# A change to a kernel

A Trainium2 kernel in Tile for eight cores. Each change is traced through the code before it is run; then its result is given, and at the end why.

## The inputs

From the reference program:

~~~python
D_MODEL = 1024
BATCH = 1
SEQ = 256
DEPTH = 1
GRID_W = 64
CTX_LEN = 256
HEAD_DIM = 64
KV_HEADS = 2
A_HEADS = 8
B_HEADS = 8
GROUP = A_HEADS // KV_HEADS
Q_BLOCK = 128
WINDOW = 128
BAND = Q_BLOCK + 2 * WINDOW
ROPE_HALF = HEAD_DIM // 2
ROPE_THETA = 10000.0
N_EXPERTS = 32
TOP_K = 4
D_EXPERT = D_MODEL
SWIGLU_ALPHA = 1.702
SWIGLU_LIMIT = 7.0
RMS_EPS = 1e-6
ATTN_SCALE = HEAD_DIM ** -0.5
NEG_INF = -1e30
KV_W = KV_HEADS * HEAD_DIM
Q_A = A_HEADS * HEAD_DIM
Q_B = B_HEADS * HEAD_DIM
KV_COLS = 4 * KV_W
IN_COLS = KV_COLS + Q_A + Q_B + 2 * D_MODEL
kernel_name = 'hybrid_gated_gqa_window_moe_dit_block'
_drawn_inputs = setup_float32
def setup_float32(seed: int = 0) -> dict:
    key = jax.random.key(0)
    ks = jax.random.split(key, 22)
    L, D = DEPTH, D_MODEL
    def nrm(k, shape, scale):
        return jax.random.normal(k, shape, jnp.float32) * scale
    return {
        'x': nrm(ks[0], (BATCH, SEQ, D), 1.0),
        'c': nrm(ks[1], (BATCH, D), 1.0),
        'ctx': nrm(ks[2], (BATCH, CTX_LEN, D), 1.0),
        'c_ctx': nrm(ks[3], (D,), 1.0),
        'w_mod': nrm(ks[4], (L, D, 6 * D), 0.5 * D ** -0.5),
        'b_mod': nrm(ks[5], (L, 6 * D), 0.01),
        'norm1_g': 1.0 + nrm(ks[6], (L, D), 0.02),
        'norm2_g': 1.0 + nrm(ks[7], (L, D), 0.02),
        'w_in': nrm(ks[8], (L, D, IN_COLS), D ** -0.5),
        'q_norm_g': 1.0 + nrm(ks[9], (L, HEAD_DIM), 0.02),
        'k_norm_g': 1.0 + nrm(ks[10], (L, HEAD_DIM), 0.02),
        'sink': nrm(ks[11], (L, B_HEADS), 0.5),
        'w_br_a': nrm(ks[12], (L, Q_A, D), Q_A ** -0.5),
        'w_br_b': nrm(ks[13], (L, Q_B, D), Q_B ** -0.5),
        'w_o': nrm(ks[14], (L, D, D), D ** -0.5),
        'w_router': nrm(ks[15], (L, D, N_EXPERTS), D ** -0.5),
        'b_router': nrm(ks[16], (L, N_EXPERTS), 0.01),
        'w_e1': nrm(ks[17], (L, N_EXPERTS, D, 2 * D_EXPERT), D ** -0.5),
        'b_e1': nrm(ks[18], (L, N_EXPERTS, 2 * D_EXPERT), 0.01),
        'w_e2': nrm(ks[19], (L, N_EXPERTS, D_EXPERT, D), D_EXPERT ** -0.5),
        'b_e2': nrm(ks[20], (L, N_EXPERTS, D), 0.01),
        'final_g': 1.0 + nrm(ks[21], (D,), 0.02),
    }
def setup_float32(seed=0):
    import zlib
    import numpy as np
    out = dict(_drawn_inputs(seed))
    spreads = {}
    factors = {'ctx': 2.775,
     'b_mod': 3.109,
     'norm1_g': 8.0,
     'norm2_g': 3.688,
     'q_norm_g': 8.0,
     'k_norm_g': 8.0,
     'sink': 8.0,
     'b_router': 4.85,
     'b_e1': 23.485,
     'b_e2': 64.0,
     'final_g': 7.346}
    for name, (base, spread) in spreads.items():
        noise = np.random.default_rng([zlib.crc32(name.encode()), seed]).standard_normal(out[name].shape)
        drawn = base * np.exp(spread * noise) if base else spread * noise
        out[name] = __import__('jax').numpy.asarray(drawn.astype(out[name].dtype))
    for name, factor in factors.items():
        out[name] = (out[name] * factor).astype(out[name].dtype)
    return out
def setup_inputs():
    return {k: jnp.asarray(v).astype(jnp.bfloat16) for k, v in setup_float32(0).items()}
~~~

## The kernel

This version passes the check below. Parts that the changes do not touch are left out, as marked.

~~~python
import numpy as np
import concourse.bass as bass
import concourse.tile as tile
from concourse import mybir
BF = mybir.dt.bfloat16
F32 = mybir.dt.float32
HF = mybir.dt.float16
AF = mybir.ActivationFunctionType
ALU = mybir.AluOpType
AX = mybir.AxisListType
CAPS = (18, 28, 37, 42)
AHEAD = 900
C = 64
NPBF = mybir.dt.np(BF) if hasattr(mybir.dt, "np") else None
def input_shard_spec():
    s = ("core_a", "core_b", "hbm")
    return {
        "w_mod": (None, None, s),
        "b_mod": (None, s),
        "sink": (None, s),
        "w_br_a": (None, None, s),
        "w_br_b": (None, None, s),
        "w_o": (None, s, None),
        "w_e1": (None, s, None, None),
        "b_e1": (None, s, None),
        "w_e2": (None, s, None, None),
    }
def _bf16(a):
    import ml_dtypes
    return np.ascontiguousarray(np.asarray(a, np.float32).astype(ml_dtypes.bfloat16))
def _constants():
    i = np.arange(128)
    ident = np.eye(128)
    upper = (i[:, None] < i[None, :]).astype(np.float32)
    blk = (i[:, None] // 4 == i[None, :] // 4).astype(np.float32)
    m0 = np.where(i[None, :] > i[:, None], -1e30, 0.0)
    m1 = np.where(i[None, :] < i[:, None], -1e30, 0.0)
    iota1 = np.tile(np.arange(1, C + 1), (128, 1))
    sel = np.zeros((128, 128))
    for q in range(4):
        sel[q, q::4] = 1.0
    cb = np.concatenate([upper, m0, m1, iota1, sel, blk], axis=1)
    inv = 10000.0 ** (-(np.arange(16, dtype=np.float64) * 2.0 / 32))
    tok = np.arange(256)
    ang = np.concatenate([(tok // 64)[:, None] * inv, (tok % 64)[:, None] * inv], axis=1)
    cos, sin = np.cos(ang), np.sin(ang)
    ct = np.zeros((256, 64))
    st = np.zeros((256, 64))
    for h in range(2):
        ct[:, 32 * h : 32 * h + 16] = ct[:, 32 * h + 16 : 32 * h + 32] = cos[:, 16 * h : 16 * h + 16]
        st[:, 32 * h : 32 * h + 16] = -sin[:, 16 * h : 16 * h + 16]
        st[:, 32 * h + 16 : 32 * h + 32] = sin[:, 16 * h : 16 * h + 16]
    cr = np.concatenate([ct[:128], ct[128:], st[:128], st[128:]], axis=1)
    return _bf16(ident), _bf16(cb), np.ascontiguousarray(cr.astype(np.float32))
def kernel(tc, ins, outs):
    nc = tc.nc
    G = [list(range(8))]
    V, S, T, P, SY = nc.vector, nc.scalar, nc.tensor, nc.gpsimd, nc.sync
    ET = mybir.EngineType
# ... lines 60 to 63 left out
    pid = SY.partition_id()
# ... lines 65 to 68 left out
    ):
        n_ps = [0]
        def ps(shape=(128, 512), dt=F32):
            n_ps[0] += 1
            return pp.tile(list(shape), dt, name=f"ps{n_ps[0]}", tag="ps")
        def t_(shape, dt, name, tag=None, bufs=1):
            return cp.tile(list(shape), dt, name=name, tag=tag or name, bufs=bufs)
        W1B, W2B = 11, 12
        def big(shape, name, dt=BF):
            return wp.tile(list(shape), dt, name=name, tag="w1", bufs=W1B)
        def mid(shape, name, dt=BF):
            return wp.tile(list(shape), dt, name=name, tag="w2", bufs=W2B)
        mhalf = t_([128, 4], F32, "mhalf")
        V.memset(mhalf[:], -0.5)
        def rsq(out, in_, eps):
            P.tensor_scalar(out, in_, eps, None, op0=ALU.add)
            P.tensor_tensor(out, out, mhalf[:, 0 : out.shape[-1]], op=ALU.pow)
        modC = t_([128, 8, 12], F32, "modC")
        yAll = t_([128, 8, 256], HF, "yAll")
        oRcv = t_([128, 8, 256], HF, "oRcv")
        h2All = t_([128, 2, 1024], BF, "h2All")
        cwRcv = t_([128, 2, 4], F32, "cwRcv")
        mRcv, fRcv = yAll, h2All[:].rearrange("p t (r n) -> p (t r) n", r=4)
        rc = [modC, yAll, oRcv, h2All, cwRcv]
        with tc.collective(replica_groups=G, shared_outs=[r[:] for r in rc], sems=7) as cc, \
             nc.allow_non_contiguous_dma("small column loads"), \
             tc.manual_schedule(engines={ET.PE, ET.Activation, ET.DVE, ET.Pool, ET.SP}):
            s_mod, s_y, s_o, s_h2, s_cw, s_m, s_f = cc.sems
            flight = []
            def ld(out, in_, kb=0):
                i_ = SY.dma_start(out=out, in_=in_)
                ahead = 0
                for j_, b in reversed(flight):
                    if ahead >= AHEAD:
                        tc.add_manual_dep(i_.ins, j_.ins.name, mybir.DependencyInfo(mybir.DependencyClass.Sync, mybir.DependencyReason.DATA), reason="bounded queue")
                        break
                    ahead += b
                if kb:
                    flight.append((i_, kb))
                return i_
            crow = t_([16, 128], BF, "crow")
            ld(crow[0:8], ins["c"][0, :].rearrange("(t p) -> t p", p=128))
# ... lines 111 to 131 left out
            n1r = t_([8, 128], BF, "n1r")
            ld(n1r[:], ins["norm1_g"][0].rearrange("(t p) -> t p", p=128))
            cr = t_(list(cr_np.shape), F32, "cr")
            ld(cr[:], cr_d[:, :], 128)
            ropeC = cr[:, 0:128].rearrange("p (t d) -> p t d", t=2)
            ropeS = cr[:, 128:256].rearrange("p (t d) -> p t d", t=2)
            gqk = t_([128, 2, 64], BF, "gqk")
            ld(gqk[:, 0], ins["q_norm_g"][:, :].to_broadcast([128, 64]))
            ld(gqk[:, 1], ins["k_norm_g"][:, :].to_broadcast([128, 64]))
            win = big([128, 8, 384], "win")
            wing = mid([128, 8, 256], "wing")
            xn = big([128, 4, 1024], "xn", HF)
            hT = big([128, 8, 512], "hT", HF)
            oP = mid([128, 2, 1024], "oP", HF)
            w_in = ins["w_in"][0].rearrange("(t p) n -> p t n", p=128)
            kvh = pid // 4
            cols = [
                (128, 64, kvh * 64), (192, 64, 256 + kvh * 64),
                (0, 64, 512 + pid * 64), (64, 64, 1024 + pid * 64),
                (256, 64, 128 + kvh * 64), (320, 64, 384 + kvh * 64),
            ]
            for o, n, src in cols:
                ld(win[:, :, o : o + n], w_in[:, :, bass.ds(src, n)], 240)
            blk_ = t_([128, 128], F32, "blk")
            idf_ = t_([128, 128], F32, "idf")
            ones_ = t_([128, 128], BF, "ones")
            blk, idf, ones = blk_[:], idf_[:], ones_[:]
            ld(cb[:], cb_d[:, :], 180)
            for g in range(2):
                ld(wing[:, :, 128 * g : 128 * g + 128], w_in[:, :, bass.ds(1536 + 1024 * g + pid * 128, 128)], 480)
                if g == 0:
                    snk = t_([128, 1], BF, "snk")
                    ld(snk[:], ins["sink"][:, :].to_broadcast([128, 1]))
            wbr = t_([128, 8, 128], BF, "wbr")
            ld(wbr[0:64], ins["w_br_a"][0].rearrange("(j p) n -> p j n", p=64), 240)
            ngb = t_([4, 2, 256], BF, "ngb")
            ld(ngb[:, 0], ins["norm2_g"][0].rearrange("(q n) -> q n", q=4))
            ld(wbr[64:128], ins["w_br_b"][0].rearrange("(j p) n -> p j n", p=64), 240)
            ld(ngb[:, 1], ins["final_g"][:].rearrange("(q n) -> q n", q=4))
            wo = t_([128, 1024], BF, "wo")
            ld(wo[:], ins["w_o"][0], 256)
            xloc = t_([128, 256], BF, "xloc")
            ld(xloc[:], ins["x"][0][bass.ds(pid * 32, 32), :].rearrange("a (q n) -> (a q) n", q=4))
            wrb = t_([128, 8, 32], BF, "wrb")
            ld(wrb[:], ins["w_router"][0].rearrange("(b p) e -> p b e", p=128), 150)
            w1t, w2t = {}, {}
            todo = []
            late = []
            for pr in range(2):
                for c in range(4):
                    todo += [(k, 2 * pr + n, c, h) for k in (1, 2) for n in range(2) for h in range(4 if k == 1 else 2)]
            fed = [0]
            gates = []
            def feed(upto=10**6):
                while todo and fed[0] < upto:
                    kd, e, c, h = todo[0]
                    if h == 0:
                        if free[kd] == 0:
                            return
                        free[kd] -= 1
                        (w1t if kd == 1 else w2t)[e, c] = big([128, 8, 512], f"w1_{e}_{c}") if kd == 1 else mid([128, 2, 1024], f"w2_{e}_{c}")
                    todo.pop(0)
                    if kd == 1:
                        i_ = ld(w1t[e, c][:, 2 * h : 2 * h + 2], ins["w_e1"][0, e].rearrange("(t p) n -> p t n", p=128)[:, 2 * h : 2 * h + 2, c * 512 : c * 512 + 512], 256)
                    else:
                        i_ = ld(w2t[e, c][:, h], ins["w_e2"][0, e, c * 256 + 128 * h : c * 256 + 128 * h + 128], 256)
                    for g in gates:
                        tc.add_manual_dep(i_.ins, g.ins.name, mybir.DependencyInfo(mybir.DependencyClass.Sync, mybir.DependencyReason.DATA), reason="behind the exchange")
                    gates.clear()
                    fed[0] += 1
                    if late:
                        late.pop(0)()
            def release(kd, n):
                free[kd] += n
                feed(cap[0])
            cap = [0]
            def gate(inst, upto):
                gates.append(inst)
                cap[0] = upto
                feed(upto)
# ... lines 212 to 221 left out
            def warm(n):
                wps = ps()
                for _ in range(n):
                    T.matmul(wps[:], lhsT=ident, rhs=wsrc[0], start=True, stop=True)
# ... lines 226 to 242 left out
            def stats(j):
                S.activation(junk[:], xs[:, j], AF.Square, accum_out=ss[:, j : j + 1])
                V.scalar_tensor_tensor(junk2[:], xs[:, j + 1], 1.0, xs[:, j + 1], op0=ALU.mult, op1=ALU.mult, accum_out=ss[:, j + 1 : j + 2])
                rsq(rs[:, j : j + 2], ss[:, j : j + 2], 1024e-6)
            def normed(j):
                for i in (j, j + 1):
                    V.tensor_scalar(xn[:, i], xs[:, i], rs[:, i : i + 1], 32.0, op0=ALU.mult, op1=ALU.mult)
# ... lines 250 to 260 left out
            i_ = cc.remote_dma_broadcast_einops(modC[:], modL[:], remote_sem=s_mod, repeat="R p f -> S p R f")
            cc.wait_inc(s_mod, i_, acquire=[modC[:]])
            release(1, 1)
            release(2, 1)
# ... lines 265 to 270 left out
            def rope_tables():
                P.tensor_copy(gall[:], gqk[:])
                for b in range(2):
                    P.tensor_copy(rv[:, :, b, :], gv[:, :, 1 - b, :])
                for i in range(2):
                    for tab, src, g in ((Ct, ropeC, gall), (St, ropeS, grot)):
                        P.tensor_tensor(tab[:, i, :, 0], g[:], src[:, i].unsqueeze(1).to_broadcast([128, 2, 64]), op=ALU.mult)
                        S.copy(tab[:, i, :, 1], src[:, i].unsqueeze(1).to_broadcast([128, 2, 64]))
# ... lines 279 to 321 left out
            def proj(i):
                pj = ps([128, 256])
                lo = 0 if i < 2 else 128
                for k in (0, 4, 1, 5, 2, 6, 3, 7):
                    T.matmul(pj[:, lo:256], lhsT=hT[:, k, i * 128 : i * 128 + 128], rhs=win[:, k, lo:256], start=(k == 0), stop=(k == 7))
                for n, h in enumerate((0, 2) if i < 2 else (2,)):
                    S.activation(jk[:], pj[:, h * 64 : h * 64 + 64], AF.Square, accum_out=ssh[:, i, n : n + 1])
                nh = 2 if i < 2 else 1
                rsq(rsh[:, i, 0:nh], ssh[:, i, 0:nh], 64e-6)
                return pj
# ... lines 332 to 347 left out
            def ctxk(i, pj):
                yb = ybs[i]
                t1 = t_([128, 64], F32, f"ck{i}", "ck", 2)
                V.tensor_scalar(t1[:], pj[:, 128:192], rsh[:, i, 0:1], 8.0, op0=ALU.mult, op1=ALU.mult)
                V.tensor_tensor(yb[:, 128:192], t1[:], gall[:, 1], op=ALU.mult)
                S.copy(yb[:, 192:256], pj[:, 192:256])
                T.transpose(ptt[:, 256 + i * 128 : 256 + i * 128 + 128], yb[:, 128:256], identh[:])
# ... lines 355 to 386 left out
            def sm_max(i, b):
                mx = t_([128, 1], F32, f"mx{i}{b}")
                nm = nms[i, b] = t_([128, 1], F32, f"nm{i}{b}")
                V.reduce_max(mx[:], pss[i, b][:], axis=AX.X)
                if b == 1:
                    V.scalar_tensor_tensor(mx[:], mx[:], 0.125, sk[:], op0=ALU.mult, op1=ALU.max)
                V.tensor_scalar(nm[:], mx[:], -0.125 if b == 0 else -1.0, None, op0=ALU.mult)
            def sm_exp(i, b):
                pe = pes[i, b] = t_([128, 512], HF, f"pe{i}{b}", "pe", 4)
                sm = sms[i, b] = t_([128, 1], F32, f"sm{i}{b}")
                S.activation(pe[:], pss[i, b][:], AF.Exp, scale=0.125, bias=nms[i, b][:], accum_out=sm[:])
                if b == 1:
                    es = t_([128, 1], F32, f"es{i}")
                    S.activation(es[:], sk[:], AF.Exp, bias=nms[i, b][:])
                    sms[i, 2] = es
            py, pz = ps([128, 256]), ps([128, 256])
            def sm_t(i, b, eng):
                ppt = ps([128, 512], HF)
                for j in range(4):
                    T.transpose(ppt[:, j * 128 : j * 128 + 128], pes[i, b][:, j * 128 : j * 128 + 128], identh[:])
                pT = pTs[i, b] = t_([128, 512], HF, f"pT{i}{b}", "pT", 3)
                eng(pT[:], ppt[:])
            ris = {}
            def sm_ri(i, b):
                sm = sms[i, b]
                if b == 1:
                    V.tensor_tensor(sm[:], sm[:], sms[i, 2][:], op=ALU.add)
                ri = ris[i, b] = t_([128, 1], F32, f"ri{i}{b}")
                V.reciprocal(ri[:], sm[:])
            def sm_z(i, b):
                T.matmul(pz[64 * b : 64 * b + 64, i * 128 : i * 128 + 128], lhsT=ris[i, b][:].to_broadcast([128, 64]), rhs=idf, start=True, stop=True)
            def sm_pv(i, b):
                sl = slice(64 * b, 64 * b + 64)
                for j in range(4):
                    T.matmul(py[sl, i * 128 : i * 128 + 128], lhsT=vv[:, j, sl], rhs=pTs[i, b][:, j * 128 : j * 128 + 128], start=(j == 0), stop=(j == 3))
            rows = t_([128, 6, 256], F32, "rows")
            bcs = []
            for v in range(4):
                if v % 2 == 0:
                    bc2 = t_([128, 2, 2, 128], F32, f"bc{v}", "gbb", 2)
                bc = bc2[:, v % 2]
                bcs.append(bc)
                for b in range(2):
                    P.tensor_copy(bc[:, b].rearrange("p (t q) -> p t q", q=4), mcv[:, 0, 8 * (v + 2) + b : 8 * (v + 2) + b + 7 : 2].unsqueeze(1).to_broadcast([128, 32, 4]))
            def row_mm(v):
                pr_ = ps([128, 2, 128])
                for b in range(2):
                    T.matmul(pr_[:, b], lhsT=bcs[v][:, b], rhs=idf, start=True, stop=True)
                return pr_
            sm_max(0, 0)
            sm_exp(0, 0)
# ... lines 438 to 462 left out
            i_ = cc.remote_dma_broadcast_einops(yAll[:], yT[:], remote_sem=s_y, repeat="R p f -> S p R f")
            cc.wait_inc(s_y, i_, acquire=[yAll[:]])
            gate(g_, CAPS[1])
            for v in range(4):
# ... lines 467 to 479 left out
            for g in range(2):
                V.tensor_copy(be1c[:, :, :, :, g, :].rearrange("p a c n j -> p a n c j"), pb1[:, g, :].rearrange("p (a n c j) -> p a n c j", a=2, n=2, c=4))
            wr = t_([128, 8, 32], F32, "wr")
            V.tensor_copy(wr[:], wrb[:])
            warm(10)
            pa, pbb = ps([128, 256]), ps([128, 256])
            for j in range(8):
                T.matmul(pa[:], lhsT=wbr[0:64, j], rhs=yAll[0:64, j], start=(j == 0), stop=(j == 7))
                T.matmul(pbb[:], lhsT=wbr[64:128, j], rhs=yAll[64:128, j], start=(j == 0), stop=(j == 7))
            ma = t_([128, 256], F32, "ma", "rt1", 2)
            mb = t_([128, 256], F32, "mb", "rt1", 2)
            mg = t_([128, 256], HF, "mg")
            V.scalar_tensor_tensor(ma[:], tg[:, 0], 1.0, pa[:], op0=ALU.add, op1=ALU.mult)
            V.scalar_tensor_tensor(mb[:], tg[:, 1], 1.0, pbb[:], op0=ALU.add, op1=ALU.mult)
            V.tensor_tensor(mg[:], ma[:], mb[:], op=ALU.add)
            mgv = mg[:].rearrange("p (i t) -> p t i", t=2)
            for i in range(2):
                for h in range(2):
                    po = ps()
                    T.matmul(po[:], lhsT=mgv[:, i, :], rhs=wo[:, h * 512 : h * 512 + 512], start=True, stop=True)
                    g_ = (V.tensor_copy if h == 0 else S.copy)(oP[:, i, h * 512 : h * 512 + 512], po[:])
            i_ = cc.remote_dma_broadcast_einops(
                oRcv[:], oP[:].rearrange("p t (q n) -> p (t q) n", q=4), remote_sem=s_o,
                rearrange="R (S p) j n -> S (p j) R n")
            cc.wait_inc(s_o, i_, acquire=[oRcv[:]])
            gate(g_, CAPS[2])
            release(2, 1)
            warm(16)
            pos = ps([128, 256])
            for r in range(8):
                T.matmul(pos[:], lhsT=identh[:], rhs=oRcv[:, r], start=(r == 0), stop=(r == 7))
            x1 = t_([128, 256], F32, "x1")
            V.scalar_tensor_tensor(x1[:], pos[:], 0.5, g1r, op0=ALU.mult, op1=ALU.mult)
            V.tensor_tensor(x1[:], x1[:], xloc[:], op=ALU.add)
            jq = t_([128, 256], F32, "jq", "rt2", 2)
            def row_rstd(x, name):
                s1 = t_([128, 1], F32, name + "s")
                V.scalar_tensor_tensor(jq[:], x[:], 1.0, x[:], op0=ALU.mult, op1=ALU.mult, accum_out=s1[:])
                pt_ = ps([128, 1])
                T.matmul(pt_[:], lhsT=blk, rhs=s1[:], start=True, stop=True)
                r1 = t_([128, 1], F32, name + "r")
                V.tensor_scalar(r1[:], pt_[:], 1.0 / 1024, 1e-6, op0=ALU.mult, op1=ALU.add)
                r2 = t_([128, 1], F32, name + "r2")
                P.tensor_tensor(r2[:], r1[:], mhalf[:, 0:1], op=ALU.pow)
                return r2
            r2 = row_rstd(x1, "n2")
            h2 = t_([128, 256], F32, "h2", "pT", 3)
            h2b = t_([128, 256], BF, "h2b")
            V.scalar_tensor_tensor(h2[:], x1[:], r2[:], A2[:], op0=ALU.mult, op1=ALU.mult)
            V.tensor_tensor(h2[:], h2[:], sh2r, op=ALU.add)
            g_ = S.copy(h2b[:], h2[:])
            i_ = cc.remote_dma_broadcast_einops(
                h2All[:].rearrange("p t (q n) -> p (t q) n", q=4), h2b[:], remote_sem=s_h2,
                repeat="R (p j) n -> S (R p) j n", sizes={"p": 16, "j": 8})
            cc.wait_inc(s_h2, i_, acquire=[h2All[:]])
            gate(g_, CAPS[3])
            ph = ps([128, 2, 128])
            for b in range(2):
                T.transpose(ph[:, b, :], h2[:, b * 128 : b * 128 + 128], idf)
            h2T = t_([128, 2, 128], F32, "h2T", "pT", 3)
            V.tensor_copy(h2T[:], ph[:])
            pl = ps([32, 32])
            hv = h2T[:].rearrange("p b (i q) -> p b q i", q=4)
            for q in range(4):
                for b in range(2):
                    T.matmul(pl[:], lhsT=hv[:, b, q, :], rhs=wr[:, q * 2 + b, :], start=(q + b == 0), stop=(q * 2 + b == 7))
            lg = t_([32, 32], F32, "lg")
            V.tensor_tensor(lg[:], pl[:], brb[:], op=ALU.add)
            m8 = t_([32, 8], F32, "m8")
            V.max(m8[:], lg[:])
            nm8 = t_([32, 1], F32, "nm8")
            V.tensor_scalar(nm8[:], m8[:, 0:1], -1.0, None, op0=ALU.mult)
            el = t_([32, 32], F32, "el")
            S.activation(el[:], lg[:], AF.Exp, bias=nm8[:])
# ... lines 554 to 557 left out
            V.reciprocal(rw[:], sw[:])
            cwn = t_([32, 32], F32, "cwn")
            g_ = V.tensor_scalar(cwn[:], cw[:], rw[:], None, op0=ALU.mult)
            i_ = cc.remote_dma_broadcast_einops(
                cwRcv[:], cwn[:], remote_sem=s_cw, rearrange="R (p t) (S e) -> S (R p) t e", sizes={"t": 2, "e": 4})
            cc.wait_inc(s_cw, i_, acquire=[cwRcv[:]])
            gate(g_, 10**6)
            warm(8)
            mk = t_([128, 8], BF, "mk")
            cwv = cwRcv[:].rearrange("p t e -> p (t e)")
            V.tensor_scalar(mk[:], cwv, 0.0, None, op0=ALU.is_gt)
            pp_ = ps([128, 8])
            T.matmul(pp_[:], lhsT=upper, rhs=mk[:], start=True, stop=False)
            T.matmul(pp_[:, 4:8], lhsT=ones, rhs=mk[:, 0:4], start=False, stop=True)
            pm_ = t_([128, 8], F32, "pm_")
            V.scalar_tensor_tensor(pm_[:], pp_[:], 1.0, mk[:], op0=ALU.add, op1=ALU.mult)
            cwh = t_([128, 8], F32, "cwh")
            V.tensor_scalar(cwh[:], cwv, 0.5, None, op0=ALU.mult)
            sel = t_([128, 2, 4, C], BF, "sel", "pe", 4)
            selw = t_([128, 2, 4, C], BF, "selw", "pe", 4)
            def mk_sel(pr):
                for i in range(2):
                    for e in (2 * pr, 2 * pr + 1):
                        a = i * 4 + e
                        V.tensor_scalar(sel[:, i, e], iota1, pm_[:, a : a + 1], None, op0=ALU.is_equal)
            xgs = []
            for pr in range(2):
                xg = t_([128, 8, 2 * C], BF, f"xg{pr}", ("Ct", "St")[pr])
                xgs.append(xg)
                mk_sel(pr)
                for k2 in range(2):
                    pgx = ps([128, 4, 2 * C])
                    for kk in range(4):
                        k = k2 * 4 + kk
                        for i in range(2):
                            T.matmul(pgx[:, kk], lhsT=h2All[:, i, k * 128 : k * 128 + 128], rhs=sel[:, i, 2 * pr : 2 * pr + 2].rearrange("p e s -> p (e s)"), start=(i == 0), stop=(i == 1))
                    (V.tensor_copy if k2 % 2 == 0 else S.copy)(xg[:, k2 * 4 : k2 * 4 + 4], pgx[:])
            for i in range(2):
                for e in range(4):
                    a = i * 4 + e
                    P.tensor_scalar(selw[:, i, e], sel[:, i, e], cwh[:, a : a + 1], None, op0=ALU.mult)
            selT = t_([128, 2, 2, 128], BF, "selT", "pe", 4)
            pst = ps([128, 2, 2, 128], BF)
            for pr in range(2):
                for i in range(2):
                    T.transpose(pst[:, pr, i], selw[:, i, 2 * pr : 2 * pr + 2].rearrange("p e s -> p (e s)"), ident)
            S.copy(selT[:], pst[:])
            pct = ps([32, 32])
            T.transpose(pct[:], cwn[:], idf[0:32, 0:32])
            c4 = t_([32, 4, 32, 4], BF, "c4", "pe", 4)
            V.memset(c4[:], 0.0)
            for q in range(4):
                V.tensor_copy(c4[:, q, :, q], pct[:])
            pbi = ps([128, 256])
            for q in range(4):
                T.matmul(pbi[:], lhsT=c4[:, q].rearrange("e i q -> e (i q)"), rhs=be2[:, q * 256 : q * 256 + 256], start=(q == 0), stop=(q == 3))
            x1b = t_([128, 256], F32, "x1b")
            V.tensor_tensor(x1b[:], pbi[:], g2r, op=ALU.mult)
            V.tensor_tensor(x1b[:], x1b[:], x1[:], op=ALU.add)
            pout = [ps() for _ in range(4)]
            acts, py2 = {}, {}
            def gemm1(pr, c):
                pu = ps([128, 2, 2, 2, C])
                for n in range(2):
                    e = 2 * pr + n
                    w1v = w1t[e, c][:].rearrange("p k (j g) -> p k g j", g=2)
                    for g in range(2):
                        for j in range(2):
                            for k in range(8):
                                T.matmul(pu[:, n, g, j], lhsT=w1v[:, k, g, j * 128 : j * 128 + 128], rhs=xgs[pr][:, k, n * C : n * C + C], start=(k == 0), stop=(k == 7))
                    release(1, 1)
                gb = t_([128, 2, 2, 2, C], F32, f"gb{pr}{c}", "gbb", 2)
                V.tensor_tensor(gb[:].rearrange("p n g j s -> p (n g j) s"), pu[:].rearrange("p n g j s -> p (n g j) s"),
                                be1c[:, pr, c].rearrange("p n g j -> p (n g j)").unsqueeze(2).to_broadcast([128, 8, C]), op=ALU.add)
                V.tensor_scalar(gb[:, :, 0], gb[:, :, 0], 7.0, None, op0=ALU.min)
                tt = t_([128, 2, 2, C], F32, f"tt{pr}{c}", "tt", 2)
                S.activation(tt[:], gb[:, :, 0], AF.Tanh, scale=0.851)
                V.tensor_scalar(gb[:, :, 1], gb[:, :, 1], 7.0, -7.0, op0=ALU.min, op1=ALU.max)
                V.scalar_tensor_tensor(gb[:, :, 1], gb[:, :, 1], 1.0, gb[:, :, 0], op0=ALU.add, op1=ALU.mult)
                a_ = acts[pr, c] = t_([128, 2, 2, C], BF, f"act{pr}{c}", "act", 2)
                V.scalar_tensor_tensor(a_[:], tt[:], 1.0, gb[:, :, 1], op0=ALU.add, op1=ALU.mult)
            def gemm2(pr, c):
                if c == 0:
                    py2[pr] = [ps(), ps()]
                for j in range(2):
                    for h in range(2):
                        for n in range(2):
                            e = 2 * pr + n
                            T.matmul(py2[pr][h][n * 64 : n * 64 + 64, :], lhsT=acts[pr, c][:, n, j], rhs=w2t[e, c][:, j, h * 512 : h * 512 + 512],
                                     start=(c + j == 0), stop=(c == 3 and j == 1))
                release(2, 2)
            def combine(pr):
                y2 = t_([128, 1024], BF, f"y2{pr}", "junk2", 1)
                for h in range(2):
                    (V.tensor_copy if h == 0 else S.copy)(y2[:, h * 512 : h * 512 + 512], py2[pr][h][:])
                for i in range(2):
                    for h in range(2):
                        T.matmul(pout[i * 2 + h][:], lhsT=selT[:, pr, i], rhs=y2[:, h * 512 : h * 512 + 512], start=(pr == 0), stop=(pr == 1))
            steps = [(pr, c) for pr in range(2) for c in range(4)]
            for n, (pr, c) in enumerate(steps):
                gemm1(pr, c)
                if n:
                    gemm2(*steps[n - 1])
                if n == 4:
                    combine(0)
            gemm2(1, 3)
            combine(1)
            mP = mid([128, 2, 1024], "mP", HF)
            for i in range(2):
                for h in range(2):
                    (V.tensor_copy if h == 0 else S.copy)(mP[:, i, h * 512 : h * 512 + 512], pout[i * 2 + h][:])
            i_ = cc.remote_dma_broadcast_einops(
                mRcv[:], mP[:].rearrange("p t (q n) -> p (t q) n", q=4), remote_sem=s_m,
                rearrange="R (S p) j n -> S (p j) R n")
            cc.wait_inc(s_m, i_, acquire=[mRcv[:]])
            pms = ps([128, 256])
            for r in range(8):
                T.matmul(pms[:], lhsT=identh[:], rhs=mRcv[:, r], start=(r == 0), stop=(r == 7))
            x2 = t_([128, 256], F32, "x2", "rt1", 2)
            V.tensor_tensor(x2[:], pms[:], g2r, op=ALU.mult)
            V.tensor_tensor(x2[:], x2[:], x1b[:], op=ALU.add)
            rf = row_rstd(x2, "nf")
            fo = t_([128, 256], BF, "fo")
            V.scalar_tensor_tensor(fo[:], x2[:], rf[:], fgr, op0=ALU.mult, op1=ALU.mult)
            i_ = cc.remote_dma_broadcast_einops(fRcv, fo[:], remote_sem=s_f, repeat="R p f -> S p R f")
            cc.wait_inc(s_f, i_, acquire=[fRcv])
            SY.dma_start(out=outs[0][0].rearrange("(r a) (q n) -> (a q) r n", r=8, q=4), in_=fRcv)
~~~

## The check

Each version is built for the chip and then run in the instruction-level simulator with its race detector on. The run must end, and the outputs must be finite and agree with the reference within bounds. A version can fail by a data race, a semaphore race, a deadlock, NaN or inf, wrong values, a read of memory that it has not written, or a refusal by the build. The simulator fills memory that was never written with NaN and refuses most reads of bytes that still belong to an earlier tile. Tile gives a tile its slot at its first write; tiles of one tag take their slots in the order in which the code first writes them, while other ready work may be reordered; a deadlock over slots is found when the kernel is built.

## Change 1, to the kernel above

~~~diff
--- before.py
+++ after.py
@@ -11,6 +11,7 @@
 CAPS = (18, 28, 37, 42)
 AHEAD = 900
 C = 64
+LIMIT = C
 NPBF = mybir.dt.np(BF) if hasattr(mybir.dt, "np") else None
 def input_shard_spec():
     s = ("core_a", "core_b", "hbm")
@@ -32,13 +33,13 @@
     i = np.arange(128)
     ident = np.eye(128)
     upper = (i[:, None] < i[None, :]).astype(np.float32)
-    blk = (i[:, None] // 4 == i[None, :] // 4).astype(np.float32)
+    blk = (i[:, None] % 32 == i[None, :] % 32).astype(np.float32)
     m0 = np.where(i[None, :] > i[:, None], -1e30, 0.0)
     m1 = np.where(i[None, :] < i[:, None], -1e30, 0.0)
     iota1 = np.tile(np.arange(1, C + 1), (128, 1))
     sel = np.zeros((128, 128))
     for q in range(4):
-        sel[q, q::4] = 1.0
+        sel[q, 32 * q : 32 * q + 32] = 1.0
     cb = np.concatenate([upper, m0, m1, iota1, sel, blk], axis=1)
     inv = 10000.0 ** (-(np.arange(16, dtype=np.float64) * 2.0 / 32))
     tok = np.arange(256)
@@ -86,14 +87,14 @@
         modC = t_([128, 8, 12], F32, "modC")
         yAll = t_([128, 8, 256], HF, "yAll")
         oRcv = t_([128, 8, 256], HF, "oRcv")
-        h2All = t_([128, 2, 1024], BF, "h2All")
+        h2All = t_([128, 4, 2, 256], BF, "h2All")
         cwRcv = t_([128, 2, 4], F32, "cwRcv")
-        mRcv, fRcv = yAll, h2All[:].rearrange("p t (r n) -> p (t r) n", r=4)
+        mRcv, fRcv = yAll, h2All[:].rearrange("p q t n -> p (q t) n")
         rc = [modC, yAll, oRcv, h2All, cwRcv]
-        with tc.collective(replica_groups=G, shared_outs=[r[:] for r in rc], sems=7) as cc, \
+        with tc.collective(replica_groups=G, shared_outs=[r[:] for r in rc], sems=9) as cc, \
              nc.allow_non_contiguous_dma("small column loads"), \
              tc.manual_schedule(engines={ET.PE, ET.Activation, ET.DVE, ET.Pool, ET.SP}):
-            s_mod, s_y, s_o, s_h2, s_cw, s_m, s_f = cc.sems
+            s_mod, s_y, s_o, s_h2, s_cw, s_m, s_m2, s_f, s_f2 = cc.sems
             flight = []
             def ld(out, in_, kb=0):
                 i_ = SY.dma_start(out=out, in_=in_)
@@ -142,7 +143,7 @@
             wing = mid([128, 8, 256], "wing")
             xn = big([128, 4, 1024], "xn", HF)
             hT = big([128, 8, 512], "hT", HF)
-            oP = mid([128, 2, 1024], "oP", HF)
+            oP = mid([128, 4, 2, 256], "oP", HF)
             w_in = ins["w_in"][0].rearrange("(t p) n -> p t n", p=128)
             kvh = pid // 4
             cols = [
@@ -171,15 +172,18 @@
             wo = t_([128, 1024], BF, "wo")
             ld(wo[:], ins["w_o"][0], 256)
             xloc = t_([128, 256], BF, "xloc")
-            ld(xloc[:], ins["x"][0][bass.ds(pid * 32, 32), :].rearrange("a (q n) -> (a q) n", q=4))
+            for q in range(4):
+                ld(xloc[32 * q : 32 * q + 32], ins["x"][0][bass.ds(pid * 32, 32), q * 256 : q * 256 + 256])
             wrb = t_([128, 8, 32], BF, "wrb")
             ld(wrb[:], ins["w_router"][0].rearrange("(b p) e -> p b e", p=128), 150)
             w1t, w2t = {}, {}
             todo = []
             late = []
-            for pr in range(2):
-                for c in range(4):
-                    todo += [(k, 2 * pr + n, c, h) for k in (1, 2) for n in range(2) for h in range(4 if k == 1 else 2)]
+            order = [(k, pr, c) for pr in range(2) for c in range(4) for k in (1, 2)]
+            order[13:15] = order[14:12:-1]
+            for k, pr, c in order[:15]:
+                todo += [(k, 2 * pr + n, c, h) for n in range(2) for h in range(4 if k == 1 else 2)]
+            todo += [(2, 2 + n, 3, h) for h in range(2) for n in range(2)]
             fed = [0]
             gates = []
             def feed(upto=10**6):
@@ -193,6 +197,8 @@
                     todo.pop(0)
                     if kd == 1:
                         i_ = ld(w1t[e, c][:, 2 * h : 2 * h + 2], ins["w_e1"][0, e].rearrange("(t p) n -> p t n", p=128)[:, 2 * h : 2 * h + 2, c * 512 : c * 512 + 512], 256)
+                    elif (e // 2, c) == (1, 3):
+                        i_ = ld(w2t[e, c][:, :, 512 * h : 512 * h + 512], ins["w_e2"][0, e, 768:1024, 512 * h : 512 * h + 512].rearrange("(j p) n -> p j n", p=128), 256)
                     else:
                         i_ = ld(w2t[e, c][:, h], ins["w_e2"][0, e, c * 256 + 128 * h : c * 256 + 128 * h + 128], 256)
                     for g in gates:
@@ -427,7 +433,7 @@
                 bc = bc2[:, v % 2]
                 bcs.append(bc)
                 for b in range(2):
-                    P.tensor_copy(bc[:, b].rearrange("p (t q) -> p t q", q=4), mcv[:, 0, 8 * (v + 2) + b : 8 * (v + 2) + b + 7 : 2].unsqueeze(1).to_broadcast([128, 32, 4]))
+                    P.tensor_copy(bc[:, b].rearrange("p (q t) -> p q t", q=4), mcv[:, 0, 8 * (v + 2) + b : 8 * (v + 2) + b + 7 : 2].unsqueeze(2).to_broadcast([128, 4, 32]))
             def row_mm(v):
                 pr_ = ps([128, 2, 128])
                 for b in range(2):
@@ -491,16 +497,17 @@
             mg = t_([128, 256], HF, "mg")
             V.scalar_tensor_tensor(ma[:], tg[:, 0], 1.0, pa[:], op0=ALU.add, op1=ALU.mult)
             V.scalar_tensor_tensor(mb[:], tg[:, 1], 1.0, pbb[:], op0=ALU.add, op1=ALU.mult)
-            V.tensor_tensor(mg[:], ma[:], mb[:], op=ALU.add)
-            mgv = mg[:].rearrange("p (i t) -> p t i", t=2)
+            tk = "p (s t i) -> p t s i"
+            mgv = mg[:].rearrange("p (t s i) -> p t s i", t=2, s=8)
+            V.tensor_tensor(mgv, ma[:].rearrange(tk, t=2, s=8), mb[:].rearrange(tk, t=2, s=8), op=ALU.add)
             for i in range(2):
                 for h in range(2):
                     po = ps()
-                    T.matmul(po[:], lhsT=mgv[:, i, :], rhs=wo[:, h * 512 : h * 512 + 512], start=True, stop=True)
-                    g_ = (V.tensor_copy if h == 0 else S.copy)(oP[:, i, h * 512 : h * 512 + 512], po[:])
+                    T.matmul(po[:], lhsT=mg[:, i * 128 : i * 128 + 128], rhs=wo[:, h * 512 : h * 512 + 512], start=True, stop=True)
+                    g_ = (V.tensor_copy if h == 0 else S.copy)(oP[:, 2 * h : 2 * h + 2, i], po[:].rearrange("p (q n) -> p q n", q=2))
             i_ = cc.remote_dma_broadcast_einops(
-                oRcv[:], oP[:].rearrange("p t (q n) -> p (t q) n", q=4), remote_sem=s_o,
-                rearrange="R (S p) j n -> S (p j) R n")
+                oRcv[:], oP[:].rearrange("p q t n -> p (q t) n"), remote_sem=s_o,
+                rearrange="R (S p) j n -> S (j p) R n")
             cc.wait_inc(s_o, i_, acquire=[oRcv[:]])
             gate(g_, CAPS[2])
             release(2, 1)
@@ -529,8 +536,8 @@
             V.tensor_tensor(h2[:], h2[:], sh2r, op=ALU.add)
             g_ = S.copy(h2b[:], h2[:])
             i_ = cc.remote_dma_broadcast_einops(
-                h2All[:].rearrange("p t (q n) -> p (t q) n", q=4), h2b[:], remote_sem=s_h2,
-                repeat="R (p j) n -> S (R p) j n", sizes={"p": 16, "j": 8})
+                h2All[:].rearrange("p q t n -> p (q t) n"), h2b[:], remote_sem=s_h2,
+                repeat="R (j p) n -> S (R p) j n", sizes={"p": 16, "j": 8})
             cc.wait_inc(s_h2, i_, acquire=[h2All[:]])
             gate(g_, CAPS[3])
             ph = ps([128, 2, 128])
@@ -539,10 +546,9 @@
             h2T = t_([128, 2, 128], F32, "h2T", "pT", 3)
             V.tensor_copy(h2T[:], ph[:])
             pl = ps([32, 32])
-            hv = h2T[:].rearrange("p b (i q) -> p b q i", q=4)
             for q in range(4):
                 for b in range(2):
-                    T.matmul(pl[:], lhsT=hv[:, b, q, :], rhs=wr[:, q * 2 + b, :], start=(q + b == 0), stop=(q * 2 + b == 7))
+                    T.matmul(pl[:], lhsT=h2T[:, b, 32 * q : 32 * q + 32], rhs=wr[:, q * 2 + b, :], start=(q + b == 0), stop=(q * 2 + b == 7))
             lg = t_([32, 32], F32, "lg")
             V.tensor_tensor(lg[:], pl[:], brb[:], op=ALU.add)
             m8 = t_([32, 8], F32, "m8")
@@ -559,7 +565,7 @@
             cwn = t_([32, 32], F32, "cwn")
             g_ = V.tensor_scalar(cwn[:], cw[:], rw[:], None, op0=ALU.mult)
             i_ = cc.remote_dma_broadcast_einops(
-                cwRcv[:], cwn[:], remote_sem=s_cw, rearrange="R (p t) (S e) -> S (R p) t e", sizes={"t": 2, "e": 4})
+                cwRcv[:], cwn[:], remote_sem=s_cw, rearrange="R (t p) (S e) -> S (R p) t e", sizes={"t": 2, "e": 4})
             cc.wait_inc(s_cw, i_, acquire=[cwRcv[:]])
             gate(g_, 10**6)
             warm(8)
@@ -571,6 +577,9 @@
             T.matmul(pp_[:, 4:8], lhsT=ones, rhs=mk[:, 0:4], start=False, stop=True)
             pm_ = t_([128, 8], F32, "pm_")
             V.scalar_tensor_tensor(pm_[:], pp_[:], 1.0, mk[:], op0=ALU.add, op1=ALU.mult)
+            pcn = ps([128, 4])
+            for i in range(2):
+                T.matmul(pcn[:], lhsT=ones, rhs=mk[:, 4 * i : 4 * i + 4], start=(i == 0), stop=(i == 1))
             cwh = t_([128, 8], F32, "cwh")
             V.tensor_scalar(cwh[:], cwv, 0.5, None, op0=ALU.mult)
             sel = t_([128, 2, 4, C], BF, "sel", "pe", 4)
@@ -590,7 +599,7 @@
                     for kk in range(4):
                         k = k2 * 4 + kk
                         for i in range(2):
-                            T.matmul(pgx[:, kk], lhsT=h2All[:, i, k * 128 : k * 128 + 128], rhs=sel[:, i, 2 * pr : 2 * pr + 2].rearrange("p e s -> p (e s)"), start=(i == 0), stop=(i == 1))
+                            T.matmul(pgx[:, kk], lhsT=h2All[:, k // 2, i, k % 2 * 128 : k % 2 * 128 + 128], rhs=sel[:, i, 2 * pr : 2 * pr + 2].rearrange("p e s -> p (e s)"), start=(i == 0), stop=(i == 1))
                     (V.tensor_copy if k2 % 2 == 0 else S.copy)(xg[:, k2 * 4 : k2 * 4 + 4], pgx[:])
             for i in range(2):
                 for e in range(4):
@@ -604,19 +613,23 @@
             S.copy(selT[:], pst[:])
             pct = ps([32, 32])
             T.transpose(pct[:], cwn[:], idf[0:32, 0:32])
-            c4 = t_([32, 4, 32, 4], BF, "c4", "pe", 4)
-            V.memset(c4[:], 0.0)
-            for q in range(4):
-                V.tensor_copy(c4[:, q, :, q], pct[:])
+            cT = t_([32, 32], BF, "cT", "n1r")
+            V.tensor_copy(cT[:], pct[:])
             pbi = ps([128, 256])
             for q in range(4):
-                T.matmul(pbi[:], lhsT=c4[:, q].rearrange("e i q -> e (i q)"), rhs=be2[:, q * 256 : q * 256 + 256], start=(q == 0), stop=(q == 3))
+                T.matmul(pbi[32 * q : 32 * q + 32], lhsT=cT[:], rhs=be2[:, q * 256 : q * 256 + 256], start=True, stop=True)
+            cmx = t_([128, 1], F32, "cmx")
+            cmi = t_([128, 1], mybir.dt.int32, "cmi")
+            V.reduce_max(cmx[:], pcn[:], axis=AX.X)
+            V.tensor_copy(cmi[:], cmx[:])
             x1b = t_([128, 256], F32, "x1b")
             V.tensor_tensor(x1b[:], pbi[:], g2r, op=ALU.mult)
             V.tensor_tensor(x1b[:], x1b[:], x1[:], op=ALU.add)
+            count = nc.values_load(cmi[0:1, 0:1], engines=[ET.PE, ET.Activation, ET.DVE, ET.Pool], min_val=0, max_val=256)
             pout = [ps() for _ in range(4)]
             acts, py2 = {}, {}
-            def gemm1(pr, c):
+            def gemm1(pr, c, xg=None):
+                xg = xg or xgs[pr]
                 pu = ps([128, 2, 2, 2, C])
                 for n in range(2):
                     e = 2 * pr + n
@@ -624,7 +637,7 @@
                     for g in range(2):
                         for j in range(2):
                             for k in range(8):
-                                T.matmul(pu[:, n, g, j], lhsT=w1v[:, k, g, j * 128 : j * 128 + 128], rhs=xgs[pr][:, k, n * C : n * C + C], start=(k == 0), stop=(k == 7))
+                                T.matmul(pu[:, n, g, j], lhsT=w1v[:, k, g, j * 128 : j * 128 + 128], rhs=xg[:, k, n * C : n * C + C], start=(k == 0), stop=(k == 7))
                     release(1, 1)
                 gb = t_([128, 2, 2, 2, C], F32, f"gb{pr}{c}", "gbb", 2)
                 V.tensor_tensor(gb[:].rearrange("p n g j s -> p (n g j) s"), pu[:].rearrange("p n g j s -> p (n g j) s"),
@@ -636,49 +649,99 @@
                 V.scalar_tensor_tensor(gb[:, :, 1], gb[:, :, 1], 1.0, gb[:, :, 0], op0=ALU.add, op1=ALU.mult)
                 a_ = acts[pr, c] = t_([128, 2, 2, C], BF, f"act{pr}{c}", "act", 2)
                 V.scalar_tensor_tensor(a_[:], tt[:], 1.0, gb[:, :, 1], op0=ALU.add, op1=ALU.mult)
-            def gemm2(pr, c):
+            def gemm2(pr, c, hs=(0, 1)):
                 if c == 0:
                     py2[pr] = [ps(), ps()]
-                for j in range(2):
-                    for h in range(2):
+                for h in hs:
+                    for j in range(2):
+                        for n in range(2):
+                            T.matmul(py2[pr][h][n * 64 : n * 64 + 64, :], lhsT=acts[pr, c][:, n, j], rhs=w2t[2 * pr + n, c][:, j, h * 512 : h * 512 + 512],
+                                     start=(c + j == 0), stop=(c == 3 and j == 1))
+                    release(2, 1)
+            def combine(pr, h, y2, sl, first):
+                for m, eng in enumerate((V.tensor_copy, S.copy)):
+                    o = h * 512 + m * 256
+                    eng(y2[:, o : o + 256], py2[pr][h][:, m * 256 : m * 256 + 256])
+                for i in range(2):
+                    T.matmul(pout[i * 2 + h][:], lhsT=selT[:, sl, i], rhs=y2[:, h * 512 : h * 512 + 512], start=first, stop=False, skip_group_check=True)
+            def y2_(pr):
+                return t_([128, 1024], BF, f"y2{pr}", "junk2", 1)
+            def overflow():
+                xg = xgs[0]
+                V.tensor_scalar(pm_[:], pm_[:], float(-C), None, op0=ALU.add)
+                for pr in range(2):
+                    mk_sel(pr)
+                    for i in range(2):
+                        for e in (2 * pr, 2 * pr + 1):
+                            a = i * 4 + e
+                            V.tensor_scalar(selw[:, i, e], sel[:, i, e], cwh[:, a : a + 1], None, op0=ALU.mult)
+                    for k2 in range(2):
+                        pgx = ps([128, 4, 2 * C])
+                        for kk in range(4):
+                            k = k2 * 4 + kk
+                            for i in range(2):
+                                T.matmul(pgx[:, kk], lhsT=h2All[:, k // 2, i, k % 2 * 128 : k % 2 * 128 + 128], rhs=sel[:, i, 2 * pr : 2 * pr + 2].rearrange("p e s -> p (e s)"), start=(i == 0), stop=(i == 1))
+                        V.tensor_copy(xg[:, k2 * 4 : k2 * 4 + 4], pgx[:])
+                    pst = ps([128, 2, 128], BF)
+                    for i in range(2):
+                        T.transpose(pst[:, i], selw[:, i, 2 * pr : 2 * pr + 2].rearrange("p e s -> p (e s)"), ident)
+                    V.tensor_copy(selT[:, 0], pst[:])
+                    for c in range(4):
                         for n in range(2):
                             e = 2 * pr + n
-                            T.matmul(py2[pr][h][n * 64 : n * 64 + 64, :], lhsT=acts[pr, c][:, n, j], rhs=w2t[e, c][:, j, h * 512 : h * 512 + 512],
-                                     start=(c + j == 0), stop=(c == 3 and j == 1))
-                release(2, 2)
-            def combine(pr):
-                y2 = t_([128, 1024], BF, f"y2{pr}", "junk2", 1)
-                for h in range(2):
-                    (V.tensor_copy if h == 0 else S.copy)(y2[:, h * 512 : h * 512 + 512], py2[pr][h][:])
-                for i in range(2):
+                            w1t[e, c], w2t[e, c] = ov1[n], ov2[n]
+                            P.dma_start(out=ov1[n][:], in_=ins["w_e1"][0, e].rearrange("(t p) n -> p t n", p=128)[:, :, c * 512 : c * 512 + 512])
+                            P.dma_start(out=ov2[n][:], in_=ins["w_e2"][0, e, c * 256 : c * 256 + 256].rearrange("(j p) n -> p j n", p=128))
+                        gemm1(pr, c, xg)
+                        gemm2(pr, c)
+                    y2 = y2_(pr)
                     for h in range(2):
-                        T.matmul(pout[i * 2 + h][:], lhsT=selT[:, pr, i], rhs=y2[:, h * 512 : h * 512 + 512], start=(pr == 0), stop=(pr == 1))
+                        combine(pr, h, y2, 0, False)
             steps = [(pr, c) for pr in range(2) for c in range(4)]
             for n, (pr, c) in enumerate(steps):
+                if n == 4:
+                    gemm2(0, 3)
+                    y2 = y2_(0)
+                    for h in range(2):
+                        combine(0, h, y2, 0, True)
+                    assert not todo
+                    ov1 = [big([128, 8, 512], f"ov1{i}") for i in range(2)]
+                    ov2 = [mid([128, 2, 1024], f"ov2{i}") for i in range(2)]
+                    keep = dict(w1t), dict(w2t), dict(acts), dict(py2)
+                    with tc.If(count > LIMIT):
+                        for _ in range(1, 256 // C):
+                            overflow()
+                    for d, k_ in zip((w1t, w2t, acts, py2), keep):
+                        d.update(k_)
                 gemm1(pr, c)
-                if n:
+                if n % 4:
                     gemm2(*steps[n - 1])
-                if n == 4:
-                    combine(0)
-            gemm2(1, 3)
-            combine(1)
-            mP = mid([128, 2, 1024], "mP", HF)
-            for i in range(2):
-                for h in range(2):
-                    (V.tensor_copy if h == 0 else S.copy)(mP[:, i, h * 512 : h * 512 + 512], pout[i * 2 + h][:])
-            i_ = cc.remote_dma_broadcast_einops(
-                mRcv[:], mP[:].rearrange("p t (q n) -> p (t q) n", q=4), remote_sem=s_m,
-                rearrange="R (S p) j n -> S (p j) R n")
-            cc.wait_inc(s_m, i_, acquire=[mRcv[:]])
+            mP = mid([128, 4, 2, 256], "mP", HF)
+            y2 = y2_(1)
+            for h in range(2):
+                gemm2(1, 3, (h,))
+                combine(1, h, y2, 1, False)
+                for i, eng in enumerate((V.tensor_copy, S.copy)):
+                    eng(mP[:, 2 * h : 2 * h + 2, i], pout[i * 2 + h][:].rearrange("p (q n) -> p q n", q=2))
+                sm_ = (s_m, s_m2)[h]
+                half = mRcv[64 * h : 64 * h + 64]
+                i_ = cc.remote_dma_broadcast_einops(half, mP[:, 2 * h : 2 * h + 2].rearrange("p q t n -> p (q t) n"), remote_sem=sm_, rearrange="R (S p) j n -> S (j p) R n")
+                cc.wait_inc(sm_, i_, acquire=[half])
             pms = ps([128, 256])
-            for r in range(8):
-                T.matmul(pms[:], lhsT=identh[:], rhs=mRcv[:, r], start=(r == 0), stop=(r == 7))
+            for h in range(2):
+                hs = slice(64 * h, 64 * h + 64)
+                for r in range(8):
+                    T.matmul(pms[hs], lhsT=identh[hs, hs], rhs=mRcv[hs, r], start=(r == 0), stop=(r == 7))
             x2 = t_([128, 256], F32, "x2", "rt1", 2)
             V.tensor_tensor(x2[:], pms[:], g2r, op=ALU.mult)
             V.tensor_tensor(x2[:], x2[:], x1b[:], op=ALU.add)
             rf = row_rstd(x2, "nf")
             fo = t_([128, 256], BF, "fo")
             V.scalar_tensor_tensor(fo[:], x2[:], rf[:], fgr, op0=ALU.mult, op1=ALU.mult)
-            i_ = cc.remote_dma_broadcast_einops(fRcv, fo[:], remote_sem=s_f, repeat="R p f -> S p R f")
-            cc.wait_inc(s_f, i_, acquire=[fRcv])
-            SY.dma_start(out=outs[0][0].rearrange("(r a) (q n) -> (a q) r n", r=8, q=4), in_=fRcv)
+            for h in range(2):
+                hs = slice(64 * h, 64 * h + 64)
+                i_ = cc.remote_dma_broadcast_einops(fRcv[hs], fo[hs], remote_sem=(s_f, s_f2)[h], repeat="R p f -> S p R f")
+                cc.wait_inc((s_f, s_f2)[h], i_, acquire=[fRcv[hs]])
+            ov = outs[0][0].rearrange("(r a) (q n) -> q a r n", r=8, q=4)
+            for q in range(4):
+                SY.dma_start(out=ov[q], in_=fRcv[32 * q : 32 * q + 32])
~~~

### Trace

1. Hunks in order.
 - `LIMIT = C`, which is 64.
 - `blk` becomes mod-32, and `sel` rows become contiguous 32-blocks.
 - `h2All` becomes [128,4,2,256]; `fRcv` follows; semaphores go from 7 to 9.
 - `oP` becomes [128,4,2,256]; `xloc` loads in four DMAs.
 - Feed order changes, and the last `w_e2` tiles load by column half.
 - `bc` becomes (q t); `mg` is permuted; the o, h2 and cw exchanges are re-indexed.
 - The router reads `h2T` slices.
 - `pcn` (a PSUM tile), `cT` (tag n1r), `cmx`, `cmi` and `count` are new; `c4` goes.
 - `gemm1`, `gemm2` and `combine` are reshaped; `overflow` sits under `tc.If`, with `ov1` (w1) and `ov2` (w2).
 - The m and f exchanges are split in halves; the output takes four DMAs.

2. Do all row-layout users agree on partition 32q + t? `xloc[32*q : 32*q + 32]` takes feature block q. `bc` has columns 32q+t. `blk` sums partitions equal mod 32, which are the four q of one token. `pbi[32*q : ...]` puts token t at 32q+t. `h2T[:, b, 32*q : ...]` pairs with `wr[:, q*2+b]`, feature 256q+128b. The sel row q covers partitions 32q..32q+31. The lines using `sel` are left out; the printed ones agree.

3. Does the o exchange place tokens correctly? `tk` reads `ma` column 32s+16t+i and writes `mg` column 128t+16s+i. The matmul for i=1 yields partition 16s+p holding token 32s+16+p. `oP[:, 2*h : 2*h + 2, i]` stores q and t; j = 2q+t. The destination row (j p) is 32q+16t+p, so core s gets local token 16t+p at block q. First: s=0,t=0,p=0 goes to row 0. Last: j=7,p=15 goes to row 127. It agrees with step 2. The three-operand add uses three free dims, within the 3-D pattern that the Trainium skill's page on DVE scalar operands gives for tensor-tensor.

4. The h2 exchange takes source row (j p), which is 32q+16t+p, to row 16R+p, index j=2q+t. So tile i=t holds token 32R+16t+p. The cw exchange takes (t p) to (R p), t: the same order. `pgx` reads `h2All[:, k // 2, i, k % 2 * 128 ...]`: k=5 gives q=2, offset 128, feature 640. `selT` then returns tokens in that order and `mP` repeats the oP layout. Consistent.

5. Feed order. Index 13 is (2,1,2) and 14 is (1,1,3); the slice swaps them. The final four are e2h0, e3h0, e2h1, e3h1, each tile allocated at its h=0. Each half loads `[:, :, 512h:512h+512]` from rows 768 to 1023, so both halves fill the tile. All bytes that gemm2 reads are written.

6. `release(2, 1)` now fires after h=0, while h=1 still reads both w2 tiles. Could a new load overwrite them? Tile's slot release depends on every accessor, so the DMA waits for the h=1 matmuls. Could that close a cycle? SP then waits for PE, but those h=1 matmuls need only weights already queued earlier on SP and an `acts` tile. PE needs nothing behind the blocked DMA. No cycle.

7. `assert not todo` at n=4: eight w1 releases and eight w2 releases have been made, besides the earlier ones. The initial `free` is left out. Live w1 tiles are then eight of pr 1, plus two `ov1`: 10 of 11. For w2, eight plus two plus later `mP`: 11 of 12, with `wing` and `oP` finished. Sixteen expert tiles need 16 credits; 8 returned leaves 8 to come from the pool, which 11 and 12 slots allow once the early tiles return theirs. The printed lines show no shortfall.

8. PSUM tiles. `pcn` is written after `pp_` and read after `pbi`; between come four `pgx`, `pst`, `pct`, `pbi`. The pool depth is left out, but the main loop needs pout 4 + py2 2 + pu 2 = 8, the number of banks. pout is first written at combine(0), after `pcn` is gone. Inside overflow: pout 4, py2 2, two rotating for `pgx`, `pst` or `pu`. Fits.

9. Accumulation in pout: combine(0) has start=True, overflow and combine(1) start=False. Each pout tile is a full bank and no other start lands there, so bits stay set and the sum adds. stop is never true; the Trainium skill's PSUM page says last_mm has no observable effect, and the check is skipped explicitly. In `pbi`, four starts each clear one 32-partition quadrant, so no group erases another.

10. `pms`: row tile 0 writes partitions 0-63 and row tile 64 writes 64-127 of one bank. Is this a bank conflict? The Trainium skill's PSUM page quotes the vendor that different row tiles must not access one bank at once, while its measured error concerns one bank × quadrant. The halves here touch disjoint quadrants, and start clears only written quadrants. The h=1 matmuls also sit behind the `s_m2` wait. The measured form of the rule is not met; some doubt stays because nothing else printed separates the two runs.

11. Branch. `count` is the largest count of the core's four experts: `ones` times `mk` over both tiles, max over four, cast to int32. 256 tokens × 4 / 32 gives a mean of 32, and the old code passes with 64 slots, so the branch is probably not taken. If taken: `pm_` drops by 64 per pass, three passes reach 256, unselected entries go negative and match nothing. `xgs[0]` and `selT[:, 0]` are overwritten after their last ordinary use; `xgs[1]` and slot 1 survive. `keep` restores `w1t`, `w2t` and py2[0]; py2[1] is renewed at gemm2(1,0). The `junk2` slot is used in sequence.

12. Registers: `count` is loaded on PE, Activation, DVE and Pool. Every instruction within overflow runs on these, its DMAs being `P.dma_start`; SP has none. The two weights per pair are written before gemm1 and gemm2 read them. How the builder treats SP at the If is not settled by the printed lines.

13. Split exchanges. Half h of mP has j=4, p=16, giving 64 rows to `mRcv[64h:]`, R=8. Each has its own semaphore, so no wait can be met by the other half. All cores send h=0 first, so its wait ends everywhere. A peer's write into `yAll` follows its receipt of this core's later exchanges, hence after this core's `yAll` reads. `fo` arrives only after this core's mP halves left, after its last `h2All` read. Output `ov[q]` is [32,8,256] against `fRcv[32q:32q+32]`, matching.

14. `cT` takes the n1r slot: n1r has 256 bytes a partition, cT 64. Engines: V reads PSUM `pct` and `pcn`, legal. `combine` has V and S reading one py2 bank; Tile serialises same-bank pairs of engines.

15. Weighing: no fault is certain on the printed lines. The riskiest access is the two row tiles in `pms`, closed by disjoint quadrants, followed by the If with SP outside it, closed by overflow placing nothing on SP. The forecast is a pass.

Verdict before the run: it passes the check (chance of passing: 73 in 100).

### Result

The version passed the check.

## Why change 1 passed

A near version deadlocked:

~~~text
concourse.bass_interp.DeadlockException: Deadlock detected!
Tile act00_1560 (needed by I-1438, BassTileConditionalBlock from kernel.py::713) is waiting for a slot of tag 'act' of pool 'cst' (bufs=2); only 1 of that tag's slots is held (by act10_1415), but this control-flow block can't start until as many are free as its body uses.
If the tiles on a line above must be live at the same time, raise bufs= for their tag or give some of them another tag.
Core 0, ins I-2227, InstMatmult from kernel.py::640 deadlocked waiting for instruction I-2136, InstMatmult from kernel.py::640 to start in instruction I-2227
[cut]
~~~

From that version to this one:

~~~diff
--- before.py
+++ after.py
@@ -700,8 +700,6 @@
             steps = [(pr, c) for pr in range(2) for c in range(4)]
             for n, (pr, c) in enumerate(steps):
-                gemm1(pr, c)
-                if n:
-                    gemm2(*steps[n - 1])
                 if n == 4:
+                    gemm2(0, 3)
                     y2 = y2_(0)
                     for h in range(2):
@@ -712,8 +710,11 @@
                     keep = dict(w1t), dict(w2t), dict(acts), dict(py2)
                     with tc.If(count > LIMIT):
-                        with tc.For_i(1, 256 // C):
+                        for _ in range(1, 256 // C):
                             overflow()
                     for d, k_ in zip((w1t, w2t, acts, py2), keep):
                         d.update(k_)
+                gemm1(pr, c)
+                if n % 4:
+                    gemm2(*steps[n - 1])
             mP = mid([128, 4, 2, 256], "mP", HF)
             y2 = y2_(1)
~~~

The riskiest place is the `act` tag across `tc.If(count > LIMIT)`. `a_` takes it with two buffers, and `overflow` calls `gemm1`, which writes further `act` tiles.

The rule comes from the message: the conditional block "can't start until as many are free as its body uses".

In the near version, at n = 4, `gemm1(pr, c)` wrote act10 before the block. Its reader, `gemm2(*steps[n - 1])` for (1, 0), came at n = 5, after the block. The message names both ends: act00_1560 in the body wants a slot, act10_1415 holds one. One of two stayed free, which was not enough. The block waited for act10's release, and that release waited for a matmul behind the block.

Here `gemm2(0, 3)` stands before the block, so act03 is read out, and `gemm1(pr, c)` stands after it, so act10 is not yet written. No `act` tile is live and both slots are free. `if n % 4` skips the repeat at n = 4, and n = 5 to 7 run (1, 0) to (1, 2).

The same edit replaced `For_i` by a Python range. The message does not blame the loop, and either edit alone is not run. The near failure came from Tile's slot check, so no program reached a chip.

The trace in hindsight. The forecast was right, but no step decided this risk. Steps 7 and 8 counted w1, w2 and PSUM slots around the block, and step 11 followed `junk2`; the two `act` slots were never counted, and step 15 gives the two row tiles in `pms` as "The riskiest access" instead. Recounted: w1 8 + 2 = 10 of 11, w2 8 + 2 + 1 = 11 of 12, mean 1024 / 32 = 32, three passes to 256; all hold.

Steps 2, 7 and 8 rested partly on left-out lines (the uses of `sel`, the initial `free`, the PSUM depth).

The pass settles that the build accepts SP outside the branch (step 12). It does not settle, for a chip, the two row tiles writing one bank in `pms`: the vendor text on the Trainium skill's PSUM page forbids simultaneous access, while the measured error was in one quadrant.

To carry over. When a conditional block's body allocates tiles of a shared tag, list for each such tag the tiles written before the block and read after it that the body does not use, and check that the remaining slots cover what the body uses, at most the tag's `bufs`.
